# LoRA-adapted weight, column-normalised and scaled, multiplied into a batch of activations

A Trainium2 kernel in Tile, and a series of changes to it. Each change is traced through the code, then its result is given.

The kernel builds `w_final` once: PE, vector and scalar form W plus the LoRA product, its column norms and the scaling by `m`, using slices of `y_ps` as scratch. It then streams eight blocks of 4096 rows of `x` through five `x_bufs`, as 64 chunks or 32 pairs of chunks. For each pair gpsimd rounds to bf16 in `xb_bufs`, PE transposes into `xt_ps`, vector copies to `xt_bufs`, PE multiplies into the two `y_ps` buffers, and scalar copies each product back over the chunk of `x` it came from before a DMA stores it. PE runs its part as a hardware loop of 16 trips and takes one count at a time from `rounded`, `copied` and `room`; the other engines wait on the rising counts `turned` and `product`. Loads of blocks 5 to 7 wait for the stores of blocks 0 to 2, and the semaphores in `late` cover the remaining stores after the body.

## The reference

~~~python
import numpy as np
def setup_inputs():
    batch, seq_len, in_dim, out_dim = 16, 2048, 256, 256
    rank = 16
    return {
        "x": np.random.randn(batch, seq_len, in_dim).astype(np.float32),
        "W": np.random.randn(in_dim, out_dim).astype(np.float32) * 0.02,
        "lora_A": np.random.randn(in_dim, rank).astype(np.float32) * 0.02,
        "lora_B": np.random.randn(rank, out_dim).astype(np.float32) * 0.02,
        "m": np.abs(np.random.randn(out_dim).astype(np.float32)) + 0.1,
        "scale": np.float32(1.0),
    }
def reference(x: np.ndarray, W: np.ndarray, lora_A: np.ndarray, lora_B: np.ndarray,
              m: np.ndarray, scale: float) -> np.ndarray:
    batch, seq_len, in_dim = x.shape
    out_dim = W.shape[1]
    W_adapted = W + scale * (lora_A @ lora_B)
    W_norm = np.sqrt(np.sum(W_adapted ** 2, axis=0, keepdims=True) + 1e-8)
    W_normalized = W_adapted / W_norm
    W_final = W_normalized * m
    x_flat = x.reshape(-1, in_dim)
    y = x_flat @ W_final
    return y.reshape(batch, seq_len, out_dim).astype(np.float32)
import numpy as _np_drawn
_drawn = setup_inputs
def setup_inputs():
    _np_drawn.random.seed(185791344)
    return _drawn()
~~~

## The kernel

This version passes the check below.

~~~python
from contextlib import ExitStack
import concourse.bass as bass
import concourse.tile as tile
from concourse import bass_utils, mybir
from concourse.masks import make_identity
from concourse._compat import with_exitstack
@with_exitstack
def kernel_body(
    ctx: ExitStack,
    tc: tile.TileContext,
    x: bass.AP,
    W: bass.AP,
    lora_A: bass.AP,
    lora_B: bass.AP,
    m: bass.AP,
    scale: float,
    out: bass.AP,
):
    nc = tc.nc
    P = 128
    FP32 = mybir.dt.float32
    BF16 = mybir.dt.bfloat16
    AF = mybir.ActivationFunctionType
    ALU = mybir.AluOpType
    x_flat = x.flatten_outer_dims()
    out_flat = out.flatten_outer_dims()
    N, IN = x_flat.shape
    OUT = W.shape[1]
    R = lora_A.shape[1]
    KC = IN // P
    J = 4
    DJ = 32
    BLK = DJ * P
    NBLK = N // BLK
    assert IN == OUT and IN % P == 0 and OUT % P == 0 and N % BLK == 0
    XBUFS = 5
    CH = DJ // J
    NCH = NBLK * CH
    NPR = NCH // 2
    PRB = CH // 2
    NXB = 2
    NXT = 2
    F8 = 2 * J * P
    PE = mybir.EngineType.PE
    critical = ExitStack()
    critical.enter_context(tc.tile_critical())
    def sb(name, shape, dtype):
        return ctx.enter_context(nc.sbuf_tensor(name, shape, dtype))
    def ps(name, shape, dtype):
        return ctx.enter_context(nc.psum_tensor(name, shape, dtype))
    x_bufs = [sb(f"x_sb{k}", [P, DJ, IN], FP32) for k in range(XBUFS)]
    xb_bufs = [sb(f"xb{k}", [P, 2 * J, IN], BF16) for k in range(NXB)]
    xt_bufs = [sb(f"xt{k}", [P, F8, KC], BF16) for k in range(NXT)]
    w_nat = sb("w_nat", [P, KC, OUT], FP32)
    a_nat = sb("a_nat", [P, KC, R], FP32)
    b_nat = sb("b_nat", [R, OUT], FP32)
    m_row = sb("m_row", [1, OUT], FP32)
    identity = sb("identity", [P, P], FP32)
    zeros = sb("zeros", [P, P], FP32)
    ones = sb("ones", [P, P], FP32)
    eps_col = sb("eps_col", [P, 1], FP32)
    warm = sb("warm", [P, 1], FP32)
    b_bf = sb("b_bf", [R, OUT], BF16)
    aT = sb("aT", [R, KC * P], BF16)
    wa = sb("wa", [P, KC, OUT], FP32)
    sq = sb("sq", [P, KC, OUT], FP32)
    wam = sb("wam", [P, KC, OUT], FP32)
    norm = sb("norm", [P, OUT], FP32)
    rnorm = sb("rnorm", [P, OUT], FP32)
    m_all = sb("m_all", [P, OUT], FP32)
    marks = sb("marks", [16, 17, 32], FP32)
    w_final = sb("w_final", [P, KC, OUT], BF16)
    xt_ps = [ps(f"xt_ps{k}", [P, F8], FP32) for k in range(2)]
    y_ps = [ps(f"y_ps{k}", [P, J, OUT], FP32) for k in range(2)]
    aT_ps = y_ps[0][0:R, 0, :]
    ab_ps = y_ps[0][:, 2:4, :]
    n2_ps = y_ps[1][:, 0, :]
    mb_ps = y_ps[1][:, 2, :]
    late = [nc.alloc_semaphore(f"store{b}") for b in range(NBLK - XBUFS, NBLK + 1)]
    sems = {f"store{NBLK - XBUFS + k}": s for k, s in enumerate(late)}
    def sem(name):
        if name not in sems:
            sems[name] = tc.alloc_semaphore(name)
        return sems[name]
    parts = [(b * CH, CH) for b in range(NBLK - 1)]
    parts += [(NCH - CH, CH // 2), (NCH - CH // 2, CH // 2)]
    part_of = {}
    for n, (g0, cnt) in enumerate(parts):
        for g in range(g0, g0 + cnt):
            part_of[g] = n
    def in_sbuf(g0, cnt):
        b, c = divmod(g0, CH)
        return x_bufs[b % XBUFS][:, c * J : (c + cnt) * J, :]
    def in_dram(dram, g0, cnt):
        return dram[g0 * J * P : (g0 + cnt) * J * P].rearrange("(p j) k -> p j k", p=P)
    def load_x(n):
        nc.sync.dma_start(
            out=in_sbuf(*parts[n]), in_=in_dram(x_flat, *parts[n])
        ).then_inc(sem(f"load{n}"), 16)
    def store_y(n):
        nc.scalar.dma_start(
            out=in_dram(out_flat, *parts[n]), in_=in_sbuf(*parts[n])
        ).then_inc(sem(f"store{n}"), 16)
    nc.scalar.dma_start(
        out=a_nat[:], in_=lora_A.rearrange("(p t) r -> p t r", t=KC)
    ).then_inc(sem("load_a"), 16)
    nc.scalar.dma_start(
        out=w_nat[:], in_=W.rearrange("(p t) o -> p t o", t=KC)
    ).then_inc(sem("load_w"), 16)
    nc.scalar.dma_start(out=b_nat[:], in_=lora_B).then_inc(sem("load_b"), 16)
    nc.scalar.dma_start(out=m_row[:], in_=m[None, :]).then_inc(sem("load_m"), 16)
    for n in range(len(parts)):
        b = parts[n][0] // CH
        if b == XBUFS and parts[n][0] % CH == 0:
            for k in range(1, 17):
                nc.sync.dma_start(
                    out=marks[0:k, k, 0 : 16 + k], in_=lora_B[0:k, 0 : 16 + k]
                ).then_inc(sem("marks"), 16)
        if b >= XBUFS and parts[n][0] % CH == 0:
            nc.sync.wait_ge(sem(f"store{b - XBUFS}"), 16)
        load_x(n)
    nc.sync.wait_ge(sem("marks"), 256)
    nc.gpsimd.memset(zeros[:], 0.0).then_inc(sem("pool"), 1)
    nc.gpsimd.wait_ge(sem("pool"), 1)
    nc.gpsimd.affine_select(
        out=identity[:],
        in_=zeros[:],
        compare_op=ALU.not_equal,
        fill=1.0,
        base=0,
        pattern=[[-1, P]],
        channel_multiplier=1,
    ).then_inc(sem("ident"), 1)
    for p in range(NPR):
        b, c = divmod(p, PRB)
        if p == 0 or part_of[2 * p - 1] != part_of[2 * p]:
            nc.gpsimd.wait_ge(sem(f"load{part_of[2 * p]}"), 16)
        if p >= NXB:
            nc.gpsimd.wait_ge(sem("turned"), p - NXB + 1)
        nc.gpsimd.tensor_copy(
            out=xb_bufs[p % NXB][:],
            in_=x_bufs[b % XBUFS][:, 2 * c * J : 2 * (c + 1) * J, :],
        ).then_inc(sem("rounded"), 1)
    nc.gpsimd.wait_ge(sem("turned"), NPR - NXB + 1)
    nc.gpsimd.memset(xb_bufs[NPR % NXB][:], 0.0).then_inc(sem("rounded"), 1)
    dv = sem("dve")
    nc.vector.memset(ones[:], 1.0)
    nc.vector.memset(eps_col[:], 1e-8).then_inc(dv, 1)
    nc.vector.wait_ge(sem("load_b"), 16)
    nc.vector.tensor_copy(out=b_bf[:], in_=b_nat[:])
    nc.vector.wait_ge(sem("pe"), 1)
    nc.vector.tensor_copy(out=aT[:], in_=aT_ps).then_inc(dv, 1)
    nc.vector.wait_ge(sem("load_w"), 16)
    nc.vector.wait_ge(sem("pe"), 2)
    nc.vector.scalar_tensor_tensor(
        out=wa[:], in0=ab_ps, scalar=float(scale), in1=w_nat[:], op0=ALU.mult, op1=ALU.add
    ).then_inc(dv, 1)
    nc.vector.wait_ge(dv, 3)
    nc.vector.tensor_mul(out=sq[:], in0=wa[:], in1=wa[:]).then_inc(dv, 1)
    nc.vector.wait_ge(sem("pe"), 4)
    nc.vector.tensor_copy(out=m_all[:], in_=mb_ps).then_inc(dv, 1)
    nc.vector.wait_ge(dv, 5)
    for t in range(KC):
        i = nc.vector.tensor_mul(out=wam[:, t], in0=wa[:, t], in1=m_all[:])
    i.then_inc(dv, 1)
    nc.vector.wait_ge(sem("act"), 1)
    nc.vector.reciprocal(out=rnorm[:], in_=norm[:]).then_inc(dv, 1)
    nc.vector.wait_ge(dv, 7)
    for t in range(KC):
        i = nc.vector.tensor_mul(out=w_final[:, t], in0=wam[:, t], in1=rnorm[:])
    i.then_inc(dv, 1)
    for p in range(NPR):
        nc.vector.wait_ge(sem("turned"), p + 1)
        nc.vector.tensor_copy(
            out=xt_bufs[p % NXT][:].rearrange("p r t -> p (r t)").bitcast(FP32),
            in_=xt_ps[p % 2][:],
        ).then_inc(sem("copied"), 1)
    nc.scalar.wait_ge(dv, 1)
    nc.scalar.activation(out=warm[:], in_=eps_col[:], func=AF.Sqrt)
    nc.scalar.wait_ge(sem("pe"), 3)
    nc.scalar.activation(
        out=norm[:], in_=n2_ps, func=AF.Sqrt, bias=eps_col[:]
    ).then_inc(sem("act"), 1)
    for g in range(NCH):
        b, c = divmod(g, CH)
        nc.scalar.wait_ge(sem("product"), g + 1)
        nc.scalar.copy(
            out=x_bufs[b % XBUFS][:, c * J : (c + 1) * J, :], in_=y_ps[g % 2][:]
        ).then_inc(sem("room"), 1)
        n = part_of[g]
        if g == NCH - 1 or part_of[g + 1] != n:
            nc.scalar.drain().then_inc(sem("done"), 1)
            nc.scalar.wait_ge(sem("done"), n + 1)
            store_y(n)
    pe = sem("pe")
    nc.tensor.wait_ge(sem("ident"), 1)
    nc.tensor.wait_ge(sem("load_a"), 16)
    for t in range(KC):
        i = nc.tensor.transpose(aT_ps[:, t * P : (t + 1) * P], a_nat[:, t, :], identity[:])
    i.then_inc(pe, 1)
    nc.tensor.wait_ge(dv, 2)
    for t in range(KC):
        i = nc.tensor.matmul(
            ab_ps[:, t, :], aT[:, t * P : (t + 1) * P], b_bf[:], start=True, stop=True
        )
    i.then_inc(pe, 1)
    nc.tensor.wait_ge(dv, 4)
    for t in range(KC):
        i = nc.tensor.matmul(
            n2_ps, ones[:], sq[:, t, :], start=(t == 0), stop=(t == KC - 1)
        )
    i.then_inc(pe, 1)
    nc.tensor.wait_ge(sem("load_m"), 16)
    nc.tensor.matmul(mb_ps, ones[0:1, :], m_row[:], start=True, stop=True).then_inc(pe, 1)
    nc.tensor.wait_ge(dv, 8)
    nc.tensor.sem_inc(sem("room"), 2)
    def take(name):
        nc.tensor.sem_inc(sem(name), -1).wait_op(sem(name), 1, "sem-ge")
    j_order = []
    for a in range(J // 2):
        j_order.append(a)
        j_order.append(a + J // 2)
    def turned(p):
        take("rounded")
        for j in range(2 * J):
            i = nc.tensor.transpose(
                xt_ps[p % 2][:, j * P : (j + 1) * P],
                xb_bufs[p % NXB][:, j, :].bitcast(FP32),
                identity[:],
            )
        i.then_inc(sem("turned"), 1)
    def product(p):
        take("copied")
        for h in range(2):
            take("room")
            for t in range(KC):
                for j in j_order:
                    r = (h * J + j) * P
                    i = nc.tensor.matmul(
                        y_ps[h][:, j, :],
                        xt_bufs[p % NXT][:, r : r + P, t],
                        w_final[:, t, :],
                        start=(t == 0 and (j % (J // 2)) == 0),
                        stop=(t == KC - 1 and (j % (J // 2)) == (J // 2) - 1),
                    )
            i.then_inc(sem("product"), 1)
    turned(0)
    with nc.Fori(0, NPR // 2, 1, engines=[PE], head_slot={PE: 128}):
        turned(1)
        product(0)
        product(1)
        turned(0)
    critical.close()
    tc.close()
    tc.compile()
    for s in late:
        nc.sync.wait_ge(s, 16)
        nc.sync.sem_clear(s)
_INS = ['x', 'W', 'lora_A', 'lora_B', 'm', 'scale']
_OUTS = [((16, 2048, 256), 'float32')]
_NUMBERS = {'scale': 1.0}
def kernel(**inputs):
    import numpy as _np
    import concourse.bacc as _bacc
    import concourse.tile as _tile
    from concourse import mybir as _mybir
    from concourse.bass_utils import run_bass_kernel_spmd as _run
    nc = _bacc.Bacc("TRN2", target_bir_lowering=False, num_devices=1)
    arrays, args = {}, []
    for name in _INS:
        if name in _NUMBERS:
            args.append(_NUMBERS[name])
            continue
        a = _np.ascontiguousarray(inputs[name])
        if a.dtype.kind in "iu":
            a = a.astype(_np.int64)
        arrays[f"in_{name}_dram"] = a
        args.append(nc.dram_tensor(f"in_{name}_dram", a.shape, _mybir.dt.from_np(a.dtype), kind="ExternalInput").ap())
    for i, (shape, dtype) in enumerate(_OUTS):
        dt = _mybir.dt.from_np(_np.dtype(dtype))
        args.append(nc.dram_tensor(f"out_{i}_dram", shape, dt, kind="ExternalOutput").ap())
    with _tile.TileContext(nc) as tc:
        kernel_body(tc, *args)
    r = _run(nc, [arrays], core_ids=[0])
    got = tuple(r.results[0][f"out_{i}_dram"] for i in range(len(_OUTS)))
    return got[0]
~~~

## The check

Each version is built for the chip and then run in the instruction-level simulator with its race detector on. The run must end, and the outputs must be finite and agree with the reference within bounds. A version can fail by a data race (a PSUM bank conflict among them), a semaphore race, a deadlock, NaN or inf, wrong values, a read of memory that it has not written, or a refusal by the build. The simulator fills memory that was never written with NaN and refuses most reads of bytes that still belong to an earlier tile. Tile gives a tile its slot at its first write; tiles of one tag take their slots in the order in which the code first writes them, while other ready work may be reordered; a deadlock over slots is found when the kernel is built.

## Change 1, to the kernel above

~~~diff
--- before.py
+++ after.py
@@ -68,7 +68,7 @@
     norm = sb("norm", [P, OUT], FP32)
     rnorm = sb("rnorm", [P, OUT], FP32)
     m_all = sb("m_all", [P, OUT], FP32)
-    marks = sb("marks", [16, 17, 32], FP32)
+    marks = sb("marks", [16, 32], FP32)
     w_final = sb("w_final", [P, KC, OUT], BF16)
     xt_ps = [ps(f"xt_ps{k}", [P, F8], FP32) for k in range(2)]
     y_ps = [ps(f"y_ps{k}", [P, J, OUT], FP32) for k in range(2)]
@@ -114,12 +114,12 @@
         if b == XBUFS and parts[n][0] % CH == 0:
             for k in range(1, 17):
                 nc.sync.dma_start(
-                    out=marks[0:k, k, 0 : 16 + k], in_=lora_B[0:k, 0 : 16 + k]
+                    out=marks[0:k, 0 : 16 + k], in_=lora_B[0:k, 0 : 16 + k]
                 ).then_inc(sem("marks"), 16)
+                nc.sync.wait_ge(sem("marks"), 16 * k)
         if b >= XBUFS and parts[n][0] % CH == 0:
             nc.sync.wait_ge(sem(f"store{b - XBUFS}"), 16)
         load_x(n)
-    nc.sync.wait_ge(sem("marks"), 256)
     nc.gpsimd.memset(zeros[:], 0.0).then_inc(sem("pool"), 1)
     nc.gpsimd.wait_ge(sem("pool"), 1)
     nc.gpsimd.affine_select(
~~~

The change shrinks `marks` to one [16, 32] buffer that all sixteen small DMAs write in turn, and moves the wait on the `marks` semaphore into the loop, after each DMA. Two things are to be checked: whether each overlapping write of the `marks` buffer has landed before the next is issued, and whether all sixteen completions are waited for before the kernel ends.

The loop `for k in range(1, 17)` issues its DMAs from `nc.sync`. DMA k writes `marks[0:k, 0 : 16 + k]`, so each one overlaps all earlier ones, and the largest, `marks[0:16, 0:32]`, is exactly the new buffer. Each adds 16 to `marks`, and `nc.sync.wait_ge(sem("marks"), 16 * k)` stands directly behind it. After k DMAs the count can be 16k only if all k have given their full 16, and the full 16 of a DMA means that all its data has landed. One DMA into `marks` is in flight at a time, and every overlapping write follows a landed one.

The wait for k = 16 asks for 256, which is 16 times 16. It runs in the iteration for `parts[5]`, which is (40, 8), ahead of the wait for `store0` and of `load_x(5)`, so the queue passes it before its later loads. The source is the input `lora_B`, so these DMAs depend on no engine, and loads 0 to 4 are already issued. All sixteen completions are waited for and the queue cannot stick there.

Verdict: it passes the check.

Result: the version passed the check.

## Change 2, to the kernel above

~~~diff
--- before.py
+++ after.py
@@ -39,6 +39,7 @@
     NPR = NCH // 2
     PRB = CH // 2
     NXB = 2
+    HOLD = 13
     NXT = 2
     F8 = 2 * J * P
     PE = mybir.EngineType.PE
@@ -68,7 +69,6 @@
     norm = sb("norm", [P, OUT], FP32)
     rnorm = sb("rnorm", [P, OUT], FP32)
     m_all = sb("m_all", [P, OUT], FP32)
-    marks = sb("marks", [16, 17, 32], FP32)
     w_final = sb("w_final", [P, KC, OUT], BF16)
     xt_ps = [ps(f"xt_ps{k}", [P, F8], FP32) for k in range(2)]
     y_ps = [ps(f"y_ps{k}", [P, J, OUT], FP32) for k in range(2)]
@@ -82,44 +82,41 @@
         if name not in sems:
             sems[name] = tc.alloc_semaphore(name)
         return sems[name]
-    parts = [(b * CH, CH) for b in range(NBLK - 1)]
-    parts += [(NCH - CH, CH // 2), (NCH - CH // 2, CH // 2)]
-    part_of = {}
-    for n, (g0, cnt) in enumerate(parts):
-        for g in range(g0, g0 + cnt):
-            part_of[g] = n
+    loads = [(0, 2), (2, CH - 2)] + [(b * CH, CH) for b in range(1, NBLK - 1)]
+    loads += [(NCH - CH, CH // 2), (NCH - CH // 2, CH // 2)]
+    load_of = {g: n for n, (g0, cnt) in enumerate(loads) for g in range(g0, g0 + cnt)}
+    stores = [(b * CH, CH) for b in range(NBLK - 1)]
+    stores += [(NCH - CH, CH // 2), (NCH - CH // 2, CH // 2)]
+    issue = [max(g0 + cnt - 1, HOLD + n) for n, (g0, cnt) in enumerate(stores)]
     def in_sbuf(g0, cnt):
         b, c = divmod(g0, CH)
         return x_bufs[b % XBUFS][:, c * J : (c + cnt) * J, :]
     def in_dram(dram, g0, cnt):
+        if g0 + cnt <= CH:
+            block = dram[0:BLK].rearrange("(p j) k -> p j k", p=P)
+            return block[:, g0 * J : (g0 + cnt) * J, :]
         return dram[g0 * J * P : (g0 + cnt) * J * P].rearrange("(p j) k -> p j k", p=P)
     def load_x(n):
         nc.sync.dma_start(
-            out=in_sbuf(*parts[n]), in_=in_dram(x_flat, *parts[n])
+            out=in_sbuf(*loads[n]), in_=in_dram(x_flat, *loads[n])
         ).then_inc(sem(f"load{n}"), 16)
     def store_y(n):
         nc.scalar.dma_start(
-            out=in_dram(out_flat, *parts[n]), in_=in_sbuf(*parts[n])
+            out=in_dram(out_flat, *stores[n]), in_=in_sbuf(*stores[n])
         ).then_inc(sem(f"store{n}"), 16)
+    nc.sync.dma_start(
+        out=w_nat[:], in_=W.rearrange("(p t) o -> p t o", t=KC)
+    ).then_inc(sem("load_w"), 16)
     nc.scalar.dma_start(
         out=a_nat[:], in_=lora_A.rearrange("(p t) r -> p t r", t=KC)
     ).then_inc(sem("load_a"), 16)
-    nc.scalar.dma_start(
-        out=w_nat[:], in_=W.rearrange("(p t) o -> p t o", t=KC)
-    ).then_inc(sem("load_w"), 16)
     nc.scalar.dma_start(out=b_nat[:], in_=lora_B).then_inc(sem("load_b"), 16)
     nc.scalar.dma_start(out=m_row[:], in_=m[None, :]).then_inc(sem("load_m"), 16)
-    for n in range(len(parts)):
-        b = parts[n][0] // CH
-        if b == XBUFS and parts[n][0] % CH == 0:
-            for k in range(1, 17):
-                nc.sync.dma_start(
-                    out=marks[0:k, k, 0 : 16 + k], in_=lora_B[0:k, 0 : 16 + k]
-                ).then_inc(sem("marks"), 16)
-        if b >= XBUFS and parts[n][0] % CH == 0:
+    for n in range(len(loads)):
+        b = loads[n][0] // CH
+        if b >= XBUFS and loads[n][0] % CH == 0:
             nc.sync.wait_ge(sem(f"store{b - XBUFS}"), 16)
         load_x(n)
-    nc.sync.wait_ge(sem("marks"), 256)
     nc.gpsimd.memset(zeros[:], 0.0).then_inc(sem("pool"), 1)
     nc.gpsimd.wait_ge(sem("pool"), 1)
     nc.gpsimd.affine_select(
@@ -133,8 +130,10 @@
     ).then_inc(sem("ident"), 1)
     for p in range(NPR):
         b, c = divmod(p, PRB)
-        if p == 0 or part_of[2 * p - 1] != part_of[2 * p]:
-            nc.gpsimd.wait_ge(sem(f"load{part_of[2 * p]}"), 16)
+        if p == 0 or load_of[2 * p - 1] != load_of[2 * p]:
+            nc.gpsimd.wait_ge(sem(f"load{load_of[2 * p]}"), 16)
+        if p == 0:
+            nc.gpsimd.wait_ge(sem("dve"), 4)
         if p >= NXB:
             nc.gpsimd.wait_ge(sem("turned"), p - NXB + 1)
         nc.gpsimd.tensor_copy(
@@ -187,11 +186,11 @@
         nc.scalar.copy(
             out=x_bufs[b % XBUFS][:, c * J : (c + 1) * J, :], in_=y_ps[g % 2][:]
         ).then_inc(sem("room"), 1)
-        n = part_of[g]
-        if g == NCH - 1 or part_of[g + 1] != n:
-            nc.scalar.drain().then_inc(sem("done"), 1)
-            nc.scalar.wait_ge(sem("done"), n + 1)
-            store_y(n)
+        for n in range(len(stores)):
+            if issue[n] == g:
+                nc.scalar.drain().then_inc(sem("done"), 1)
+                nc.scalar.wait_ge(sem("done"), n + 1)
+                store_y(n)
     pe = sem("pe")
     nc.tensor.wait_ge(sem("ident"), 1)
     nc.tensor.wait_ge(sem("load_a"), 16)
@@ -212,8 +211,6 @@
     i.then_inc(pe, 1)
     nc.tensor.wait_ge(sem("load_m"), 16)
     nc.tensor.matmul(mb_ps, ones[0:1, :], m_row[:], start=True, stop=True).then_inc(pe, 1)
-    nc.tensor.wait_ge(dv, 8)
-    nc.tensor.sem_inc(sem("room"), 2)
     def take(name):
         nc.tensor.sem_inc(sem(name), -1).wait_op(sem(name), 1, "sem-ge")
     j_order = []
@@ -245,11 +242,13 @@
                     )
             i.then_inc(sem("product"), 1)
     turned(0)
+    nc.tensor.wait_ge(dv, 8)
+    nc.tensor.sem_inc(sem("room"), 2)
     with nc.Fori(0, NPR // 2, 1, engines=[PE], head_slot={PE: 128}):
         turned(1)
         product(0)
+        turned(0)
         product(1)
-        turned(0)
     critical.close()
     tc.close()
     tc.compile()
~~~

The change drops `marks`, splits the first load, holds back the first store, delays rounding and the `room` grant, and runs `turned(0)` ahead of `product(1)`. Two things are to be checked: whether `xt_ps[0]` and `xt_bufs[0]` are rewritten only after their previous contents have been read, and whether `loads`, `stores` and `issue` keep every `x_bufs` reuse behind its store.

In trip i PE runs `turned(1)` on pair 2i+1, `product(0)` on pair 2i, `turned(0)` on pair 2i+2 and `product(1)` on pair 2i+1. `product(0)` opens with the (2i+1)th `take("copied")`, and vector raises `copied` once per pair in order, so pairs 0 to 2i have left `xt_ps` before `turned(0)` writes. Vector's copy of pair 2i+2 into `xt_bufs[0]` waits for `turned` at 2i+3, raised behind the matmuls of `product(0)`. The Trainium skill's page "TensorE: Matmul & The Clock Gate" says that MATMULs complete in program order, so those reads are over.

The loads that reuse an `x_bufs` entry are 6 at (40, 8), 7 at (48, 8), 8 at (56, 4) and 9 at (60, 4). The first three wait for `store0`, `store1` and `store2`; load 9 follows on the same queue. `issue` is 13, 15, 23, 31, 39, 47, 55, 59, 63, never before a store's last chunk, and each store follows a drain. Chunk 13 belongs to block 1, whose load has no gate, so `store0` is always reached.

Verdict: it passes the check.

Result: the version passed the check.

## Change 3, on top of change 2

~~~diff
--- before.py
+++ after.py
@@ -39,7 +39,10 @@
     NPR = NCH // 2
     PRB = CH // 2
     NXB = 2
-    HOLD = 13
+    HOLD = 22
+    REST = 14
+    LATE = 52
+    IDLE = 8
     NXT = 2
     F8 = 2 * J * P
     PE = mybir.EngineType.PE
@@ -85,9 +88,15 @@
     loads = [(0, 2), (2, CH - 2)] + [(b * CH, CH) for b in range(1, NBLK - 1)]
     loads += [(NCH - CH, CH // 2), (NCH - CH // 2, CH // 2)]
     load_of = {g: n for n, (g0, cnt) in enumerate(loads) for g in range(g0, g0 + cnt)}
-    stores = [(b * CH, CH) for b in range(NBLK - 1)]
+    FULL = NBLK - XBUFS
+    stores = [(b * CH, CH) for b in range(FULL)]
+    stores += [(FULL * CH, 3), (FULL * CH + 3, CH - 3)]
+    stores += [(b * CH, CH) for b in range(FULL + 1, NBLK - 1)]
     stores += [(NCH - CH, CH // 2), (NCH - CH // 2, CH // 2)]
-    issue = [max(g0 + cnt - 1, HOLD + n) for n, (g0, cnt) in enumerate(stores)]
+    issue = [
+        max(g0 + cnt - 1, HOLD + n if n <= FULL else LATE + n - FULL - 1)
+        for n, (g0, cnt) in enumerate(stores)
+    ]
     def in_sbuf(g0, cnt):
         b, c = divmod(g0, CH)
         return x_bufs[b % XBUFS][:, c * J : (c + cnt) * J, :]
@@ -114,8 +123,9 @@
     nc.scalar.dma_start(out=m_row[:], in_=m[None, :]).then_inc(sem("load_m"), 16)
     for n in range(len(loads)):
         b = loads[n][0] // CH
-        if b >= XBUFS and loads[n][0] % CH == 0:
-            nc.sync.wait_ge(sem(f"store{b - XBUFS}"), 16)
+        if loads[n][0] == XBUFS * CH:
+            for k in range(FULL):
+                nc.sync.wait_ge(sem(f"store{k}"), 16)
         load_x(n)
     nc.gpsimd.memset(zeros[:], 0.0).then_inc(sem("pool"), 1)
     nc.gpsimd.wait_ge(sem("pool"), 1)
@@ -134,6 +144,8 @@
             nc.gpsimd.wait_ge(sem(f"load{load_of[2 * p]}"), 16)
         if p == 0:
             nc.gpsimd.wait_ge(sem("dve"), 4)
+        if p == REST:
+            nc.gpsimd.wait_ge(sem(f"store{FULL - 1}"), 16)
         if p >= NXB:
             nc.gpsimd.wait_ge(sem("turned"), p - NXB + 1)
         nc.gpsimd.tensor_copy(
@@ -142,6 +154,8 @@
         ).then_inc(sem("rounded"), 1)
     nc.gpsimd.wait_ge(sem("turned"), NPR - NXB + 1)
     nc.gpsimd.memset(xb_bufs[NPR % NXB][:], 0.0).then_inc(sem("rounded"), 1)
+    for _ in range(IDLE):
+        nc.gpsimd.wait_ge(sem("ident"), 1)
     dv = sem("dve")
     nc.vector.memset(ones[:], 1.0)
     nc.vector.memset(eps_col[:], 1e-8).then_inc(dv, 1)
~~~

The change splits block 3's store in two, delays stores through `HOLD` and `LATE`, gates the last blocks' loads and pair `REST` on early stores, and appends gpsimd waits. Two things are to be checked: whether `in_dram` gives each split store the DRAM rows that its block was loaded from, and whether `late` covers every store not waited for elsewhere.

Block 3 is loaded as (24, 8): `in_dram` views rows 12288 to 16383 as `(p j)` with 32 rows per partition, so partition 1 starts at row 12320. The store (24, 3) has `g0 + cnt` of 27, above `CH`, so `in_dram` takes 1536 rows with 12 per partition, and partition 1 starts at row 12300. Block 3 reaches `out` permuted. That is a fault of values, compared only once the run has ended.

`stores` holds three full blocks, two pieces of block 3, blocks 4 to 6 and two halves: ten entries, `store0` to `store9`. `late` comes from `range(NBLK - XBUFS, NBLK + 1)`, which is `store3` to `store8`. The loads wait for `store0` to `store2`, and gpsimd for `store2`.

`store9` is therefore allocated through `tc.alloc_semaphore` and cleared when `tc` closes. Its DMA is issued after chunk 63, and its 16 increments arrive from the DMA engines while scalar's queue has already moved on. The clear is not ordered behind them: a semaphore race inside the run, met before any comparison. The last 2048 rows of `out` are unguarded too.

Verdict: it fails with a semaphore race.

Result: the version failed with a semaphore race.

~~~text
SemaphoreRace: Pool (I-541) clears semaphore 134:store9 from 16 to 0 but is not ordered after these increments of it, which may then land after it:
  Activation (I-409) (incremented it to 16)
~~~
